# A change to a kernel

A Trainium2 kernel in raw Bass. Each change is traced through the code before it is run; then its result is given, and at the end why.

## The inputs

From the reference program:

~~~python
D_MODEL = 1024
BATCH = 1
SEQ = 512
DEPTH = 2
N_EVEN = (DEPTH + 1) // 2
N_ODD = DEPTH // 2
HG_HEADS = 4
HG_DK = 128
HG_DV = 128
HG_WIDTH = HG_HEADS * HG_DK
HG_CHUNK = 32
CV_CH = D_MODEL - HG_HEADS * HG_DV
CV_K = 31
IN_COLS = 4 * HG_WIDTH + 2 * CV_CH
POOL_WINDOWS = (2, 4, 8, 16)
POOL_GROUPS = len(POOL_WINDOWS)
POOL_CH = D_MODEL // POOL_GROUPS
MEM_LEN = 256
XA_HEADS = 4
XA_DH = D_MODEL // XA_HEADS
D_FF = -(-(8 * D_MODEL) // (3 * 256)) * 256
ALPHA = (2 * DEPTH) ** 0.25
BETA = (8 * DEPTH) ** -0.25
LN_EPS = 1e-5
RMS_EPS = 1e-6
N_A_LAYERS = DEPTH // 2
N_B_LAYERS = DEPTH - N_A_LAYERS
GLA_HEADS = 4
GLA_KEY_DIM = D_MODEL // 2
GLA_VAL_DIM = D_MODEL
GLA_HK = GLA_KEY_DIM // GLA_HEADS
GLA_HV = GLA_VAL_DIM // GLA_HEADS
GLA_GATE_RANK = 16
GLA_GATE_NORM = 16.0
GLA_CHUNK = 64
A_PROJ = 2 * GLA_KEY_DIM + 2 * GLA_VAL_DIM + GLA_GATE_RANK
SWA_HEAD_DIM = 64
SWA_Q_HEADS = D_MODEL // SWA_HEAD_DIM
SWA_GROUP = 8
SWA_KV_HEADS = SWA_Q_HEADS // SWA_GROUP
def setup_inputs(seed=0):
    out = dict(first_inputs(seed))
    for name, value in second_inputs(seed + 1).items():
        if name != "x":
            out[name + "_2"] = value
    return out
def setup_inputs(seed=0):
    import zlib
    import numpy as np
    out = dict(_drawn_inputs(seed))
    spreads = {}
    factors = {'lb_param': 4.502,
     'mem_ln_g': 8.0,
     'mem_ln_b': 3.469,
     'hg_norm_g': 8.0,
     'cv_b': 5.804,
     'cv_ln_g': 8.0,
     'cv_ln_b': 8.0,
     'pool_scale': 6.3,
     'a_onorm_2': 4.872,
     'kv_norm_2': 8.0,
     'b_sinks_2': 35.172,
     'ln_mlp_2': 3.784,
     'ln_final_2': 7.449}
    for name, (base, spread) in spreads.items():
        noise = np.random.default_rng([zlib.crc32(name.encode()), seed]).standard_normal(out[name].shape)
        drawn = base * np.exp(spread * noise) if base else spread * noise
        out[name] = __import__('jax').numpy.asarray(drawn.astype(out[name].dtype))
    for name, factor in factors.items():
        out[name] = (out[name] * factor).astype(out[name].dtype)
    return out
~~~

## The kernel

This version passes the check below. Parts that the changes do not touch are left out, as marked.

~~~python
import math
from contextlib import ExitStack
import numpy as np
import concourse.bass as bass
from concourse import mybir
F32 = mybir.dt.float32
F32R = mybir.dt.float32r
U32 = mybir.dt.uint32
ACT = mybir.ActivationFunctionType
ALU = mybir.AluOpType
AX = mybir.AxisListType
D, T, P = 1024, 512, 128
KT = D // P
TT = T // P
MEM = 256
MT = MEM // P
UNIT = 2048
# ... lines 18 to 31 left out
UNITS = {}
N_UNITS = 0
for _name, _n in STAGES:
    UNITS[_name] = N_UNITS
# ... lines 36 to 83 left out
FILL = {}
def plan_banks():
    used, full = [0] * 8, [0] * 8
    def fill(key, bank, unit=None):
        FILL[key] = (bank, used[bank], 0, unit, full[bank] + 1, 0)
        used[bank] += 1
        full[bank] += unit is None
    def loop(trips, units_per_trip, fills):
# ... lines 92 to 94 left out
        for key, b, unit in fills:
            FILL[key] = (b, u[b], per[b], unit, v[b] + 1, per_full[b] if unit is None else units_per_trip)
            u[b] += 1
            v[b] += unit is None
        for b in range(8):
            used[b] += trips * per[b]
            full[b] += trips * per_full[b]
# ... lines 102 to 104 left out
        fill((stage, j, 1), 2 * (n % 2) + 1, n)
    def pairs(stage, n):
        for j in range(n):
            pair(stage, j)
# ... lines 109 to 115 stand in the diff
        fill((name, "sq"), 7)
    def gla():
        for h in range(HEADS + 1):
            if h < HEADS:
# ... lines 120 to 127 left out
            for t in range(TT):
# ... lines 129 to 155 left out
        def step(h):
            if h < HEADS:
                fill((name, "s", h, 0), 4)
                fill((name, "s", h, 1), 5)
            if h >= 2:
                for d in range(2):
                    fill((name, "o", h - 2, d), 2 * (h % 2) + d)
            if 1 <= h <= HEADS:
                fill((name, "pT", h - 1, 0), 6)
                fill((name, "pT", h - 1, 1), 7)
# ... lines 166 to 205 left out
    norm("memn")
    pairs("g", 2), pairs("a1", 1), pairs("q", 2), token_pair("v", 0, TT)
    linear_attention("hg", HG_FILLER)
    norm("cvn")
    for l in range(2):
        if l == 0:
            pairs("mixo", 4)
# ... lines 213 to 219 stand in the diff
            pool_values(0)
            for g in range(4):
                if g < 3:
                    pool_values(g + 1)
                pool_means(g)
        norm(f"mixn{l}")
        if l == 0:
            pairs(FILLER["mixn0"], 2)
        else:
            token_pair(FILLER["mixn1"], 0, MT)
# ... lines 230 to 270 left out
FILLER = {"mixn0": "mk1a", "xan0": "mk1b", "ffnn0": "mv1a", "mixn1": "mv1b"}
SUMMED = 2
# ... lines 273 to 281 left out
class Tally:
    def __init__(self, eng, sem):
        self.eng, self.sem, self.n, self.i, self.per = eng, sem, 0, None, 0
    def step(self, ins):
        ins.then_inc(self.sem, 1)
        self.n += 1
        return self.n
    def wait(self, n=None):
        self.eng.wait_ge(self.sem, at(self.i, self.per, self.n if n is None else n))
# ... lines 291 to 296 left out
class Seen:
    def __init__(self, eng, sems):
        self.eng, self.sems, self.n = eng, sems, {}
    def next(self, name, k=1):
        self.n[name] = self.n.get(name, 0) + k
        self.eng.wait_ge(self.sems[name], self.n[name])
    def skip(self, name, k):
        self.n[name] = self.n.get(name, 0) + k
# ... lines 305 to 331 left out
def build(nc, x, mem, params, consts, table, w_gk2, sinks, w, out):
    scratch = nc.dram_tensor("rel_scratch", [16, 384], F32, kind="Internal").ap()
    with ExitStack() as ctx:
        def sb(stack, name, shape, dt=F32):
            return stack.enter_context(nc.sbuf_tensor(name, shape, dt))
        def new_sem(name):
            return ctx.enter_context(nc.semaphore(name))
# ... lines 339 to 351 left out
        act_steps, dve_steps, out_stored = new_sem("act_steps"), new_sem("dve_steps"), new_sem("out_stored")
# ... lines 353 to 355 left out
        ones = sb(ctx, "ones", [P, P])
# ... lines 357 to 374 left out
        xs = sb(ctx, "xs", [P, KT, T])
# ... lines 376 to 380 left out
        sum_x = sb(ctx, "sum_x", [P, T])
        sum_q = sb(ctx, "sum_q", [P, T])
        sq = sb(ctx, "sq", [P, 2, T])
        mean = sb(ctx, "mean", [P, T])
        rstd = sb(ctx, "rstd", [P, T])
# ... lines 386 to 404 left out
        keys, values = [mk, mk1], [mv, mv1]
# ... lines 406 to 457 left out
        def bank(key):
            return banks[FILL[key][0]]
        def wait_full(eng, key, i=None):
            b, _, _, unit, n, per = FILL[key]
            if unit is None:
                eng.wait_ge(bank_full[b], at(i, per, n))
            else:
                eng.wait_ge(unit_used, at(i, per, unit + 1))
        def wait_free(eng, key, i=None):
            b, n, per = FILL[key][:3]
            if n:
                eng.wait_ge(bank_free[b], at(i, per, n))
        def wait_drained(eng, key, i=None):
            b, n, per = FILL[key][:3]
            eng.wait_ge(bank_free[b], at(i, per, n + 1))
        def free(ins, key):
            ins.then_inc(bank_free[FILL[key][0]], 1)
# ... lines 475 to 478 left out
        def pair_keys(stage, n=4):
            return [(stage, j, m) for j in range(n) for m in range(2)]
        def last_down_keys(name):
            return [(name, "last", "d", m) for m in range(KT)]
# ... lines 483 to 486 left out
        def _(sp):
            def load(s, n):
                sp.dma_start(w_raw[:, s, :], w[n, :, :]).then_inc(raw_loaded[s], 16)
            sp.dma_start(xs[:, 0:2, :], x[:, 0:2, :]).then_inc(x_loaded[0], 16)
            half = UNIT // 2
            sp.dma_start(w_raw[:, 0, 0:half], w[0, :, 0:half]).then_inc(first_half_loaded, 16)
            sp.dma_start(xs[:, 2:4, :], x[:, 2:4, :]).then_inc(x_loaded[1], 16)
            sp.dma_start(w_raw[:, 0, half:], w[0, :, half:]).then_inc(raw_loaded[0], 16)
            for c in range(2, 4):
                sp.dma_start(xs[:, 2 * c:2 * c + 2, :], x[:, 2 * c:2 * c + 2, :]).then_inc(x_loaded[c], 16)
# ... lines 497 to 502 left out
            for k in range(KT):
                sp.wait_ge(sem["out_ready"], k + 1)
                sp.dma_start(out[:, k, :], xs[:, k, :]).then_inc(out_stored, 16)
            sp.wait_ge(out_stored, 16 * KT)
        @block.gpsimd
        def _(pool):
# ... lines 509 to 511 left out
            pool.memset(ones[:, :], 1.0).then_inc(ones_ready, 1)
# ... lines 513 to 542 left out
        def _(pe):
            seen = Seen(pe, sem)
            def mm(dst, a, b, start, stop):
                return pe.matmul(dst, a, b, start=start, stop=stop)
# ... lines 547 to 550 left out
            def full(ins, key):
                b, _, _, unit, _, _ = FILL[key]
                ins.then_inc(bank_full[b] if unit is None else unit_used, 1)
# ... lines 554 to 559 left out
            def feature_unit(stage, j, src=xtile, n=T, ready=None):
# ... lines 561 to 565 left out
                for k in range(KT):
                    if ready:
                        ready(k)
                    for m in range(2):
                        last = mm3(bank((stage, j, m))[:, 0:n], weights(c, k * 256 + m * P, P), src(k), k == 0, k == KT - 1)
                        if k == KT - 1:
                            full(last, (stage, j, m))
            def token_half(stage, p, half, src, tiles):
                c = UNITS[stage] + 2 * p + half
                pe.wait_ge(w_lo_ready, c + 1)
                for t in range(tiles):
                    key = (stage, p, t)
                    if half == 0:
                        wait_free(pe, key)
                    for k in range(KT // 2):
                        h, l = src(KT // 2 * half + k)
                        last = mm3(bank(key)[:, :], (h[:, t * P:(t + 1) * P], l[:, t * P:(t + 1) * P]),
                                   weights(c, k * T, T), half == 0 and k == 0, half == 1 and k == KT // 2 - 1)
                    if half == 1:
# ... lines 585 to 590 stand in the diff
                    wait_free(pe, mean_)
                    for k in range(tiles - SUMMED):
                        wait_tile(k)
                        mm(bank(mean_)[:, :], ones[:, :], x_at(k), k == 0, False)
                seen.next("sq_used", tiles - SUMMED - 1)
                if not all_tiles:
                    wait_free(pe, mean_)
                    mm(bank(mean_)[:, :], ones[:, :], sum_x[:, :], True, False)
                wait_free(pe, sq_)
                mm(bank(sq_)[:, :], ones[:, :], sum_q[:, :], True, False)
                for k in range(tiles - SUMMED, tiles):
# ... lines 602 to 606 left out
                seen.skip("sq_ready", tiles - SUMMED)
# ... lines 608 to 611 left out
            def xs_at(k):
                return xs[:, k, :]
            def residual_norm(name, keys_, all_tiles=False):
                layer_norm_sums(name, xs_at, lambda k: wait_drained(pe, keys_[k]), all_tiles=all_tiles)
            def rms_norm_sums(name):
                key = (name, "sq")
                seen.next("sq_used", KT - SUMMED - 1)
                wait_free(pe, key)
                mm(bank(key)[:, :], ones[:, :], sum_q[:, :], True, False)
                squares_of_last(key)
# ... lines 622 to 629 left out
            def linear_attention(name, chunk, q, k, states, kend, kpad, v_at, dv, filler):
# ... lines 631 to 633 left out
                def unit(j):
# ... lines 635 to 730 left out
            def cross_attention(l):
                name = f"xa{l}"
                def step(h):
                    if h < HEADS:
                        wait_drained(pe, (f"xq{l}", h, 1))
                        for g in range(2):
                            key = (name, "s", h, g)
                            wait_free(pe, key)
                            for t in range(2):
                                for d in range(2):
                                    f = 2 * h + d
                                    last = mm(bank(key)[:, t * MEM:(t + 1) * MEM],
                                              qf[:, f, (2 * g + t) * P:(2 * g + t + 1) * P], keys[l][:, f, :], d == 0, d == 1)
                            full(last, key)
                    if h >= 2:
                        g = h - 2
                        if l == 1 and g == 0:
                            wait_drained(pe, ("mv1b", 0, 1))
                        if h >= HEADS:
                            out_tiles(l, range(2 * (h - HEADS), 2 * (h - HEADS) + 2))
                        for mt in range(MT):
                            wait_drained(pe, (name, "pT", g, mt))
                        for d in range(2):
                            key = (name, "o", g, d)
                            wait_free(pe, key)
                            for mt in range(MT):
                                v = mt * D + g * 2 * P + d * P
                                last = mm(bank(key)[:, :], values[l][:, v:v + P], pT[:, g % 2, mt, :], mt == 0, mt == 1)
                            full(last, key)
                    if 1 <= h <= HEADS:
                        g = h - 1
                        seen.next("p_ready")
                        for mt in range(MT):
                            key = (name, "pT", g, mt)
                            wait_free(pe, key)
                            for t in range(TT):
                                last = pe.transpose(bank(key)[:, t * P:(t + 1) * P],
                                                    pr[:, g % 2, t, mt * P:(mt + 1) * P], ident[:, :])
                            full(last, key)
                return step
            def chunks(name, ready):
                U, base, gate = UNITS[name], chunk_base[name], gated[name]
# ... lines 773 to 865 left out
            def pool_values(g):
# ... lines 867 to 869 left out
                for half in range(2):
                    wait_free(pe, ("pool", "z", g, half))
# ... lines 872 to 882 left out
            def pool_means(g):
                for half in range(2):
                    wait_drained(pe, ("pool", "z", g, half))
                for m in range(2):
                    key = ("pool", 0, 2 * g + m)
                    wait_free(pe, key)
                    for t in range(TT):
                        last = mm(bank(key)[:, t * P:(t + 1) * P], zt[:, g, t, m * P:(m + 1) * P],
                                  window[:, 1 if t == 0 else 0, g, 0:P], True, t == 0)
                        if t:
                            last = mm(bank(key)[:, t * P:t * P + BAND - P], zt[:, g, t - 1, m * P:(m + 1) * P],
                                      window[:, 0, g, P:BAND], False, True)
                    full(last, key)
            for l in range(2):
                filler(FILLER[f"mixn{l}"])
# ... lines 898 to 900 left out
                for j in range(1, 4):
                    feature_unit(f"xo{l}", j)
                residual_norm(f"xan{l}", pair_keys(f"xo{l}"))
# ... lines 904 to 910 stand in the diff
                    pe.wait_ge(window_loaded, 16)
                    for g in range(4):
# ... lines 913 to 919 stand in the diff
            def first_queries(k):
                if k == 0:
                    pe.wait_ge(w_lo_ready, c + 2)
                    for m in range(2):
                        wait_free(pe, ("gq", 0, m))
                for m in range(2):
                    last = mm3(bank(("gq", 0, m))[:, :], weights(c + 1, k * 256 + m * P, P), xtile(k), k == 0, k == KT - 1)
                    if k == KT - 1:
                        full(last, ("gq", 0, m))
# ... lines 929 to 961 left out
            def tile_and_sums(name):
                def ready(k):
                    tile_ready(k)
                    if k == 2:
                        rms_norm_sums(name)
# ... lines 967 to 970 left out
            def bias_tile(m):
                wait_free(pe, ("bias", m))
                full(mm(bank(("bias", m))[:, :], flip[:, :], sf[:, m * T:(m + 1) * T], True, True), ("bias", m))
# ... lines 974 to 980 stand in the diff
            feature_unit("sk", 0, ytile, ready=kv_ready)
            for m in range(2, 8):
                bias_tile(m)
# ... lines 984 to 988 left out
            full(last, ("sv", 0, 0))
            qv = sf[:, :].rearrange("p (k t) -> p k t", k=KT)
            def swa(it):
# ... lines 992 to 995 left out
                if it < SWA_ITEMS:
                    hp, nn = it // 2, it % 2
                    if nn == 0:
                        wait_drained(pe, ("sq", hp // 2, hp % 2))
                    keys_ = [("swa", "s", it, j) for j in range(2)]
                    for j in range(2):
                        wait_free(pe, keys_[j])
# ... lines 1003 to 1013 left out
                    half_unit("sq", 1 + it // 4, it // 2 % 2, range(4 * (it % 2), 4 * (it % 2) + 4), xtile)
# ... lines 1015 to 1061 left out
            feature_unit("sq", 0, ready=tile_ready)
            wait_drained(pe, ("sv", 0, 0))
            wait_free(pe, ("svT", 0))
            for t in range(TT):
                a = slice(t * P, (t + 1) * P)
                last = pe.transpose(bank(("svT", 0))[:, a], vf[:, a], ident[:, :])
            full(last, ("svT", 0))
            for it in range(SWA_ITEMS + 2):
                swa(it)
            half_unit("so", 0, 1, range(0, 7), ytile)
            half_unit("so", 0, 0, range(7, 8), ytile, head_ready)
            half_unit("so", 0, 1, range(7, 8), ytile)
# ... lines 1074 to 1080 stand in the diff
            steps = Tally(act, act_steps)
            def give(ins, name):
                ins.then_inc(sem[name], 1)
            def split_hi(c, i=None, per=0):
                if c >= N_UNITS:
                    return
                act.wait_ge(raw_loaded[c % 2], at(i, 8 * per, 16 * (c // 2 + 1)))
                if c >= 2:
                    act.wait_ge(unit_used, at(i, per, c - 1))
                act.activation(w_hi[:, c % 2, :], w_raw[:, c % 2, :], ACT.Copy).then_inc(w_hi_ready, 1)
            def drain(key, dst, src, func=ACT.Copy, i=None, **kw):
                wait_full(act, key, i)
                free(act.activation(dst, src, func, **kw), key)
            def drain_pair(stage, j, dst, n=T, func=ACT.Copy, **kw):
                for m in range(2):
                    drain((stage, j, m), dst(m), bank((stage, j, m))[:, 0:n], func, **kw)
            def high(k, src, scale=None, dst=None):
                kw = {} if scale is None else {"scale": scale}
                give(act.activation((xh if dst is None else dst)[:, k, :], src, ACT.Copy, **kw), "x_hi")
            def square(k, src):
                if k == 2 or k >= 4:
                    seen.next("sq_used")
                give(act.activation(sq[:, k % 2, :], src, ACT.Square), "sq_ready")
            def inverse_root(dst, name):
                steps.step(act.activation(dst, dst, ACT.Ln))
                steps.wait()
                give(act.activation(dst, dst, ACT.Exp, scale=-0.5), name)
            def mean_stats(name, n, count=T, split=None):
                if split:
# ... lines 1110 to 1117 stand in the diff
                wait_drained(act, (name, "sq"))
                inverse_root(rstd[:, :], "rstd_ready")
            def apply_norm(param, l, then, n, stage=None, between=None):
                def copy_out(j):
                    if stage[:2] == "mk":
                        f = 4 * "ab".index(stage[3]) + 2 * j
                        drain_pair(stage, j, lambda m: mk1[:, f + m, :], MEM)
                    else:
                        f = 512 * "ab".index(stage[3])
                        for t in range(MT * j):
                            drain((stage, 0, t), mv1[:, t * D + f:t * D + f + T], bank((stage, 0, t))[:, :])
                for k in range(KT):
                    if stage is None:
                        if k == 4 and n is not None:
# ... lines 1132 to 1140 stand in the diff
                    then(k)
            def behind(name):
                if name == "ffnn1":
                    return UNITS["gq"]
                return UNITS[FILLER[name]] + 1 if name in FILLER else None
# ... lines 1146 to 1149 left out
            def high_of_xs(k):
                own_xn()
                high(k, xs[:, k, :])
            def residual(keys, c0, n_units, norm, n=D, first=0, gain=None):
                for j in range(n_units):
                    if j >= first:
                        split_hi(c0 + j + 1)
                    for m in range(2):
                        k = 2 * j + m
                        wait_drained(act, keys[k])
# ... lines 1160 to 1170 left out
            def chunks(name, final_squares=True):
                U, base, gate = UNITS[name], chunk_base[name], gated[name]
# ... lines 1173 to 1192 left out
                def down(c, i=None):
                    split_hi(c + 1, i, per)
# ... lines 1195 to 1200 left out
                    down(c + 2 * k_ + 1, i)
                c += trips * per
                if not gate:
                    up("late", c, 2 * trips + 1)
# ... lines 1205 to 1210 stand in the diff
            def linear_attention(name, chunk, b_, eb, kend, kpad, scale, dv, out_tile, filler, last_values, before_last=None):
                def prepare(h):
                    if h == 0:
                        seen.next("b_ready", HEADS)
# ... lines 1215 to 1217 left out
                    give(act.activation(eb[:, :], b_[:, h, :], ACT.Exp, scale=scale), "eb_ready")
                    give(act.activation(kend[:, :], b_[:, h, :], ACT.Exp, scale=-scale), "eb_ready")
                def unit(j):
# ... lines 1221 to 1283 left out
                def step(h):
                    if h >= 2:
                        key = (name, "pT", h - 2, 0)
                        drain(key, pT[:, h % 2, 0, :], bank(key)[:, :])
                    if h < HEADS:
                        seen.next("rowmax_ready")
                        for t in range(TT):
                            key = (name, "s", h, t // 2)
                            last = act.activation(pr[:, h % 2, t, :], bank(key)[:, (t % 2) * MEM:(t % 2 + 1) * MEM], ACT.Exp,
                                                  bias=rmax[:, h % 2, t:t + 1], accum_out=rsum[:, h % 2, t:t + 1])
                            if t % 2:
                                free(last, key)
                    if h >= 2:
                        for d in range(2):
                            key = (name, "o", h - 2, d)
                            wait_full(act, key)
                            high(2 * (h - 2) + d, bank(key)[:, :])
# ... lines 1301 to 1304 left out
            for half in range(2):
                a = slice(half * UNIT // 2, (half + 1) * UNIT // 2)
                act.wait_ge(raw_loaded[0] if half else first_half_loaded, 16)
                act.activation(w_hi[:, 0, a], w_raw[:, 0, a], ACT.Copy).then_inc(w_hi_ready if half else sem["first_hi"], 1)
# ... lines 1309 to 1315 left out
            U = UNITS["ag0"]
# ... lines 1317 to 1346 left out
            steps.wait()
# ... lines 1348 to 1352 left out
            def values_out():
                for t in range(TT):
                    drain(("v", 0, t), hv[:, t, :], bank(("v", 0, t))[:, :])
            split_hi(UNITS["v"] + 1)
            split_hi(UNITS["v"] + 2)
# ... lines 1358 to 1361 left out
            linear_attention("hg", 32, hb, heb, henb, kend_hg, 1.0, 1, lambda h, d: hq[:, h, :], HG_FILLER,
                             values_out, conv_squares)
            mean_stats("cvn", 512)
            for k in range(4):
                seen.next("zn_ready")
# ... lines 1367 to 1375 stand in the diff
                queries_ahead(lambda j: j and split_hi(UNITS[f"xq{l}"] + j + 1),
                              lambda j: drain_pair(f"xq{l}", j, lambda m: qf[:, 2 * j + m, :], scale=0.0625),
                              cross_attention(l), HEADS + 2)
                residual(pair_keys(f"xo{l}"), UNITS[f"xo{l}"], 4, f"xan{l}")
                stage = FILLER.get(f"xan{l}")
# ... lines 1381 to 1387 stand in the diff
                    seen.skip("tile_ready", POOL_TILES)
                    def values_out(g):
                        for half in range(2):
                            key = ("pool", "z", g, half)
                            drain(key, zt[:, g, 2 * half:2 * half + 2, :],
                                  bank(key)[:, :].rearrange("p (t n) -> p t n", t=2))
                    def scaled(k):
                        seen.next("tile_ready")
                        give(act.activation(xs[:, k, :], xs[:, k, :], ACT.Copy, scale=ALPHA), "scaled")
                    def pool_square(k):
                        wait_drained(act, ("pool", 0, k))
                        square(k, xs[:, k, :])
                    def between(k, copy_out):
                        if k == 2:
# ... lines 1402 to 1426 stand in the diff
                own_xn()
                high(k, xs[:, k, :], col("mix2_g0", k))
                square(k, xs[:, k, :])
            apply_norm("ffn", 1, first_rms, None)
            split_hi(UNITS["gq"] + 1)
            rms_stats("r0")
            split_hi(UNITS["gq"] + 2)
            for h in range(HEADS):
                z = gb[:, h, :]
                wait_drained(act, ("gkz", h))
                t = sq[:, h % 2, :]
# ... lines 1438 to 1440 left out
                steps.wait()
                steps.step(act.activation(t, t, ACT.Exp, scale=-1.0))
                steps.wait()
# ... lines 1444 to 1454 left out
            def gated_values_out(p):
                for t in range(TT):
                    key = ("gv", p, t)
                    drain(key, gv[:, t, p * T:(p + 1) * T], bank(key)[:, :], scale=rtok[:, t:t + 1])
# ... lines 1459 to 1471 left out
            def drain_bias(m):
                key = ("bias", m)
                drain(key, bias[:, 2 * m:2 * m + 2, :], bank(key)[:, :].rearrange("p (h k) -> p h k", h=2), scale=-1.0)
# ... lines 1475 to 1520 left out
        def _(dve):
# ... lines 1522 to 1524 left out
            def give(ins, name):
                ins.then_inc(sem[name], 1)
                made[name] = made.get(name, 0) + 1
            def own(name):
                dve.wait_ge(sem[name], made[name])
            def split_lo(c, i=None, per=0):
                if c >= N_UNITS:
                    return
                dve.wait_ge(w_hi_ready, at(i, per, c + 1))
                dve.tensor_tensor(w_lo[:, c % 2, :], w_raw[:, c % 2, :], w_hi[:, c % 2, :].bitcast(F32), ALU.subtract)\
                   .then_inc(w_lo_ready, 1)
            def rest(k, src, gain=None, hi=None, lo=None):
                h, l = (xh if hi is None else hi)[:, k, :].bitcast(F32), (xl if lo is None else lo)[:, k, :]
                seen.next("x_hi")
# ... lines 1539 to 1557 stand in the diff
            def residual(keys, c0, n_units, has_mean, alpha=None, first=0):
                for j in range(n_units):
                    if j >= first:
                        split_lo(c0 + j + 1)
                    for m in range(2):
                        k = 2 * j + m
                        add(k, keys[k], alpha)
                        sums_behind(k, keys, has_mean)
            def sums_behind(k, keys, has_mean):
                last = KT - SUMMED - 1
                for j in (k - 1, k) if k == last else (k - 1,):
                    if 1 <= j and k <= last:
                        wait_drained(dve, keys[j])
                        add_to_sums(j, has_mean, xs_at)
            def add(k, key, alpha=None, i=None):
                wait_full(dve, key, i)
                if alpha is None:
                    free(dve.tensor_tensor(xs[:, k, :], xs[:, k, :], bank(key)[:, :], ALU.add), key)
                else:
                    free(dve.scalar_tensor_tensor(xs[:, k, :], xs[:, k, :], alpha, bank(key)[:, :], ALU.mult, ALU.add), key)
# ... lines 1578 to 1584 stand in the diff
                give(dve.tensor_scalar(r, r, 0.0, LN_EPS, ALU.max, ALU.add), "var_ready")
# ... lines 1586 to 1618 stand in the diff
                give(rest(k, xs[:, k, :]), "tile_ready")
            def scale_residual():
                for k in range(KT):
                    last = dve.tensor_scalar(xs[:, k, :], xs[:, k, :], ALPHA, None, ALU.mult)
                steps.step(last)
                steps.wait()
            def late_rest(gain, l):
                for k in range(KT):
                    give(rest(k, xs[:, k, :], col(f"{gain}_g{l}", k)), "tile_ready")
            def chunks(name, has_mean):
                U, base, gate = UNITS[name], chunk_base[name], gated[name]
                hid, hh, hl = (fh, fhh, fhl) if gate else (mh, mhh, mhl)
# ... lines 1631 to 1633 left out
                def up(tag, c, chunk, i=None):
# ... lines 1635 to 1648 left out
                    if not gate:
                        for m in range(2):
                            h = hid[:, chunk % 2, m, :]
                            wait_drained(dve, (name, tag, "u", m), i)
                            dve.scalar_tensor_tensor(h, h, 0.0, h, ALU.max, ALU.mult).then_inc(sem["hf_ready"], 1)
# ... lines 1654 to 1671 left out
                if not gate:
                    up("late", c, 2 * trips + 1)
                    down("late", c + k_)
                    c += k_ + 1
# ... lines 1676 to 1682 stand in the diff
                for j in range(TAPS):
                    for m in range(2):
                        ct = 2 * pair + m
                        a, u = cacc[:, ct, :], cu[:, m, j:j + T]
                        wj = col("cv_w", ct * TAPS + j)
                        if j == 0:
                            ins = dve.tensor_scalar(a, u, wj, col("cv_b", ct), ALU.mult, ALU.add)
                        else:
                            dve.wait_ge(dve_steps, done[m])
                            ins = dve.scalar_tensor_tensor(a, u, wj, a, ALU.mult, ALU.add)
# ... lines 1693 to 1702 left out
            def linear_attention(name, chunk, q, k, b_, eb, kend, mask, states, dv, out_tile, gate_at, gain_at, filler, after_first=None, before_last=None):
# ... lines 1704 to 1707 left out
                def prepare(h):
# ... lines 1709 to 1713 left out
                    steps.wait()
# ... lines 1715 to 1717 left out
                def unit(j):
# ... lines 1719 to 1721 left out
                def state_steps(h, t):
# ... lines 1723 to 1726 left out
                    for c in range(n):
# ... lines 1728 to 1734 left out
                        else:
                            ins = dve.scalar_tensor_tensor(to, states[:, (i % slots) * w_:(i % slots + 1) * w_],
# ... lines 1737 to 1740 left out
                        else:
                            steps.step(ins)
                            steps.wait()
                def normed(h):
                    seen.next("rstd_ready")
                    for d in range(dv):
                        o = out_tile(h, d)
                        steps.step(dve.tensor_tensor(o, o, rstd[:, :], ALU.mult))
                        steps.wait()
# ... lines 1750 to 1796 left out
            def cross_attention(l):
                name = f"xa{l}"
                def step(h, unit=None):
                    if 2 <= h < HEADS + 2:
                        key = (name, "pT", h - 2, 1)
                        wait_full(dve, key)
                        free(dve.tensor_copy(pT[:, h % 2, 1, :], bank(key)[:, :]), key)
                    if 1 <= h <= HEADS:
                        g = h - 1
                        wait_drained(dve, (name, "s", g, 1))
                        wait_drained(dve, (name, "s", g, 0))
                        steps.step(dve.reciprocal(rinv[:, g % 2, :], rsum[:, g % 2, :]))
                        steps.wait()
                        for t in range(TT):
                            p_ = pr[:, g % 2, t, :]
                            last = dve.tensor_scalar(p_, p_, rinv[:, g % 2, t:t + 1], None, ALU.mult)
                        give(last, "p_ready")
                    if unit is not None:
                        split_lo(unit)
                    if h < HEADS:
                        for g in range(2):
                            key = (name, "s", h, g)
                            wait_full(dve, key)
                            m = rmax[:, h % 2, 2 * g:2 * g + 2]
                            last = dve.reduce_max(m, bank(key)[:, :].rearrange("p (t n) -> p t n", t=2), AX.X)
                        steps.step(last)
                        steps.wait()
                        m = rmax[:, h % 2, :]
                        give(dve.tensor_scalar(m, m, -1.0, None, ALU.mult), "rowmax_ready")
                    if h >= 3:
                        for d in range(2):
                            key = (name, "o", h - 3, d)
                            wait_full(dve, key)
                            free(rest(2 * (h - 3) + d, bank(key)[:, :]), key)
# ... lines 1831 to 1848 left out
            steps.wait()
            steps.step(dve.tensor_tensor(lbm[:, :], lbm[:, :], lbp[:, 2, :], ALU.max))
            steps.wait()
# ... lines 1852 to 1854 left out
            steps.wait()
            steps.step(dve.tensor_tensor(lbm[:, :], lbm[:, :], lbs[:, 2, :], ALU.add))
            steps.wait()
            steps.step(dve.reciprocal(lbm[:, :], lbm[:, :]))
            steps.wait()
            steps.step(dve.tensor_tensor(lb0[:, :], lbs[:, 0, :], lbm[:, :], ALU.mult))
            steps.wait()
# ... lines 1862 to 1886 left out
            for j in range(2):
                split_lo(UNITS["g"] + j + 1)
                taps(9)
                for m in range(2):
# ... lines 1891 to 1893 left out
                    free(dve.tensor_tensor(hg[:, h, :], hg[:, h, :], bank(key)[:, :], ALU.mult), key)
            split_lo(UNITS["a1"] + 1)
            variance("memn", D, MEM)
            taps(99)
            own("conv_ready")
            conv_input("a1", "ag1", cacc[:, 2:4, :])
# ... lines 1900 to 1906 stand in the diff
            split_lo(UNITS["q"] + 2)
            taps(12)
            seen.next("memn_ready")
            give(dve.tensor_tensor(meml[:, :, :], mk[:, :, :], memh[:, :, :].bitcast(F32), ALU.subtract), "mem_ready")
            split_lo(UNITS["v"] + 1)
            dve.memset(sum_x[:, :], 0.0)
            dve.wait_ge(scan32_loaded, 16)
            for h in range(HEADS):
                seen.next("logf_ready")
                give(dve.tensor_tensor_scan(hb[:, h, :], sum_q[:, :], hb[:, h, :], 0.0, ALU.mult, ALU.add), "b_ready")
            taps(4)
            split_lo(UNITS["v"] + 2)
# ... lines 1919 to 1929 left out
            split_lo(UNITS["mixo"] + 1)
            normalise("cvn", 512, lambda k: cacc[:, k, :], 4, lambda k: give(rest(4 + k, cacc[:, k, :]), "tile_ready"))
            residual(pair_keys("mixo"), UNITS["mixo"], 4, True, ALPHA, first=1)
            for l in range(2):
                stage = FILLER[f"mixn{l}"]
                normalise(f"mixn{l}", D, xs_at, KT, rest_of_xs, UNITS[stage], stage)
                step = cross_attention(l)
                split_lo(UNITS[f"xq{l}"] + 2)
                for h in range(HEADS + 3):
                    step(h, UNITS[f"xq{l}"] + 3 + h if h < 2 else None)
                residual(pair_keys(f"xo{l}"), UNITS[f"xo{l}"], 4, True, ALPHA)
                stage = FILLER.get(f"xan{l}")
# ... lines 1942 to 1955 stand in the diff
                add_to_sums(k, False, xs_at)
            normalise("ffnn1", D, xs_at, KT, first_rms, UNITS["glr"], split_behind=2)
            split_lo(UNITS["gq"] + 1)
            mean_square(("r0", "sq"), D)
# ... lines 1960 to 1962 left out
            free(dve.tensor_tensor(glow, bank(key)[:, :], rstd[:, :], ALU.mult), key)
            for j in range(2):
                if j == 1:
                    split_lo(UNITS["gq"] + 2)
# ... lines 1967 to 2035 left out
            steps.wait()
            for m in range(8):
                wait_drained(dve, ("bias", m))
            def swa(it):
                if 1 <= it <= SWA_ITEMS:
                    g = it - 1
                    for j in range(2):
# ... lines 2043 to 2045 left out
                        steps.wait()
                        steps.step(dve.reciprocal(d_, d_))
                        steps.wait()
# ... lines 2049 to 2168 left out
~~~

## The check

Each version is built for the chip and then run in the instruction-level simulator with its race detector on. The run must end, and the outputs must be finite and agree with the reference within bounds. A version can fail by a data race, a semaphore race, a deadlock, NaN or inf, wrong values, a read of memory that it has not written, or a refusal by the build. The simulator fills memory that was never written with NaN and refuses most reads of bytes that still belong to an earlier tile.

## Change 1, to the kernel above

~~~diff
--- before.py
+++ after.py
@@ -109,7 +109,7 @@
     def token_pair(stage, p, tiles):
         n = UNITS[stage] + 2 * p + 1
         for t in range(tiles):
-            fill((stage, p, t), t if tiles == TT else 2 * (p % 2) + t, n if t == tiles - 1 else None)
+            fill((stage, p, t), t if tiles == TT else 2 * (n % 2) + t, n if t == tiles - 1 else None)
     def norm(name, has_mean=True):
         if has_mean:
             fill((name, "mean"), 6)
@@ -213,7 +213,7 @@
         else:
             def pool_values(g):
                 for half in range(2):
-                    fill(("pool", "z", g, half), 2 * ((g + 1) % 2) + half, UNITS["pool"] if 2 * g + half == KT - 1 else None)
+                    fill(("pool", "z", g, half), 2 * ((g + UNITS["pool"]) % 2) + half, UNITS["pool"] if 2 * g + half == KT - 1 else None)
             def pool_means(g):
                 for m in (2 * g, 2 * g + 1):
                     fill(("pool", 0, m), (6 + m) % 4 + 4)
@@ -585,6 +585,27 @@
                         full(last, key)
                 if half == 0:
                     last.then_inc(unit_used, 1)
+            def late_norm_sums(name, keys_, has_mean=True):
+                mean_, sq_ = (name, "mean"), (name, "sq")
+                def tile_sum(k):
+                    wait_drained(pe, keys_[k])
+                    return mm(bank(mean_)[:, :], ones[:, :], xs[:, k, :], k == KT - 2, k == KT - 1)
+                def square_of(k):
+                    seen.next("sq_ready")
+                    return mm(bank(sq_)[:, :], ones[:, :], sq[:, k % 2, :], k == KT - 2, k == KT - 1)
+                seen.skip("sq_ready", KT - SUMMED)
+                if has_mean:
+                    wait_free(pe, mean_)
+                    tile_sum(KT - 2)
+                wait_free(pe, sq_)
+                square_of(KT - 2)
+                seen.next("sq_used", KT - SUMMED - 1)
+                if has_mean:
+                    mm(bank(mean_)[:, :], ones[:, :], sum_x[:, :], False, False)
+                mm(bank(sq_)[:, :], ones[:, :], sum_q[:, :], False, False)
+                if has_mean:
+                    full(tile_sum(KT - 1), mean_)
+                full(square_of(KT - 1), sq_)
             def layer_norm_sums(name, x_at, wait_tile, tiles=KT, all_tiles=False):
                 mean_, sq_ = (name, "mean"), (name, "sq")
                 if all_tiles:
@@ -904,7 +925,7 @@
                 if l == 0:
                     filler(FILLER["xan0"])
                 chunks(f"ffn{l}", tile_ready)
-                residual_norm(f"ffnn{l}", last_down_keys(f"ffn{l}"))
+                late_norm_sums(f"ffnn{l}", last_down_keys(f"ffn{l}"))
                 if l == 0:
                     filler(FILLER["ffnn0"])
                     pool_values(0)
@@ -913,7 +934,7 @@
                         if g < 3:
                             pool_values(g + 1)
                         pool_means(g)
-                    residual_norm("mixn1", [("pool", 0, m) for m in range(KT)])
+                    late_norm_sums("mixn1", [("pool", 0, m) for m in range(KT)])
             c = UNITS["glr"]
             pe.wait_ge(w_lo_ready, c + 1)
             wait_free(pe, ("glr", 0, 0))
@@ -974,7 +995,7 @@
             def kv_ready(k):
                 tile_ready(k)
                 if k == 3:
-                    rms_norm_sums("r2")
+                    late_norm_sums("r2", None, False)
             bias_tile(0)
             bias_tile(1)
             ytile = lambda k: (yh[:, k, :], yl[:, k, :])
@@ -1074,7 +1095,7 @@
             for j in range(1, 4):
                 feature_unit("so", j, ytile)
             chunks("mlp1", tile_and_sums("r3"))
-            rms_norm_sums("fin")
+            late_norm_sums("fin", None, False)
         @block.scalar
         def _(act):
             seen = Seen(act, sem)
@@ -1110,8 +1131,13 @@
                     split_hi(split)
                 key = (name, "mean")
                 wait_full(act, key)
-                give(act.activation(mean[:, 0:count], bank(key)[:, 0:count], ACT.Copy, scale=1.0 / n), "mean_ready")
-                free(act.activation(rstd[:, 0:count], bank(key)[:, 0:count], ACT.Square, scale=1.0 / n), key)
+                if name == "memn":
+                    act.activation(mean[:, 0:count], bank(key)[:, 0:count], ACT.Copy, scale=1.0 / n)
+                mean_square = act.activation(rstd[:, 0:count], bank(key)[:, 0:count], ACT.Square, scale=1.0 / n)
+                if name == "memn":
+                    free(mean_square, key)
+                else:
+                    give(mean_square, "mean_ready")
                 seen.next("var_ready")
                 inverse_root(rstd[:, 0:count], "rstd_ready")
             def rms_stats(name):
@@ -1132,9 +1158,9 @@
                             split_hi(n + 1)
                     elif between:
                         between(k, copy_out)
-                    elif k in (1, 4):
-                        copy_out(k // 3)
-                        split_hi(n + 2 + k // 3)
+                    elif k in (2, 6):
+                        copy_out(k // 4)
+                        split_hi(n + 2 + k // 4)
                     seen.next("zn_ready")
                     give(act.activation(xs[:, k, :], xs[:, k, :], ACT.Identity, scale=col(f"{param}_g{l}", k),
                                         bias=col(f"{param}_b{l}", k)), "xn_ready")
@@ -1205,6 +1231,8 @@
                     down(c + k_)
                     c += k_ + 1
                 down(c)
+                if gate:
+                    act.preload_act_table_set("natural_log_exp_and_others")
                 for k in range(KT):
                     wait_drained(act, (name, "last", "d", k))
                     square(k, xs[:, k, :])
@@ -1367,9 +1395,9 @@
                 steps.step(act.activation(cacc[:, k, :], cacc[:, k, :], ACT.Silu, scale=col("cv_g", k), bias=col("cv_lb", k)))
                 steps.wait()
                 high(4 + k, cacc[:, k, :])
+            act.preload_act_table_set("natural_log_exp_and_others")
             residual(pair_keys("mixo"), UNITS["mixo"], 4, None, first=1)
             for l in range(2):
-                act.preload_act_table_set("natural_log_exp_and_others")
                 mean_stats(f"mixn{l}", D, split=behind(f"mixn{l}"))
                 stage = FILLER[f"mixn{l}"]
                 apply_norm("mix", l, high_of_xs, UNITS[stage], stage)
@@ -1381,7 +1409,6 @@
                 apply_norm("xa", l, high_of_xs, UNITS[stage or f"ffn{l}"], stage)
                 act.preload_act_table_set("silu_and_others")
                 chunks(f"ffn{l}")
-                act.preload_act_table_set("natural_log_exp_and_others")
                 mean_stats(f"ffnn{l}", D, split=behind(f"ffnn{l}"))
                 if l == 0:
                     n = UNITS[FILLER["ffnn0"]] + 2
@@ -1402,25 +1429,21 @@
                             split_hi(n)
                         if k == 4:
                             copy_out(1)
+                        if k == 6:
                             values_out(0)
-                        if k == 6:
-                            values_out(1)
                     apply_norm("ffn", 0, high_of_xs, n - 2, FILLER["ffnn0"], between)
-                    split_hi(n + 1)
-                    scaled(0)
-                    scaled(1)
-                    values_out(2)
-                    scaled(2)
-                    scaled(3)
+                    values_out(1)
+                    for k in range(4):
+                        scaled(k)
                     pool_square(0)
                     pool_square(1)
-                    values_out(3)
-                    scaled(4)
-                    scaled(5)
+                    split_hi(n + 1)
+                    values_out(2)
                     pool_square(2)
                     pool_square(3)
-                    scaled(6)
-                    scaled(7)
+                    values_out(3)
+                    for k in range(4, KT):
+                        scaled(k)
                     for k in range(4, KT):
                         pool_square(k)
             def first_rms(k):
@@ -1539,19 +1562,35 @@
                 if gain is None:
                     return dve.tensor_tensor(l, src, h, ALU.subtract)
                 return dve.scalar_tensor_tensor(l, src, gain, h, ALU.mult, ALU.subtract)
-            def add_to_sums(k, has_mean, x_at, tiles=KT):
-                if k == 0 or k >= tiles - SUMMED:
-                    return
+            def add_to_sum_x(k, x_at):
+                if k > 1:
+                    dve.wait_ge(dve_steps, sum_step[0])
+                sum_step[0] = steps.step(dve.tensor_tensor(sum_x[:, :], x_at(0) if k == 1 else sum_x[:, :], x_at(k), ALU.add))
+            def add_to_sum_q(k, tiles=KT):
                 seen.next("sq_ready", 2 if k == 1 else 1)
-                if has_mean:
-                    if k > 1:
-                        dve.wait_ge(dve_steps, sum_step[0])
-                    sum_step[0] = steps.step(dve.tensor_tensor(sum_x[:, :], x_at(0) if k == 1 else sum_x[:, :], x_at(k), ALU.add))
                 if k > 1:
                     own("sq_used")
                 give(dve.tensor_tensor(sum_q[:, :], sq[:, 0, :] if k == 1 else sum_q[:, :], sq[:, k % 2, :], ALU.add), "sq_used")
                 if k == tiles - SUMMED - 1:
                     seen.skip("sq_ready", SUMMED)
+            def add_to_sums(k, has_mean, x_at, tiles=KT):
+                if k == 0 or k >= tiles - SUMMED:
+                    return
+                if has_mean:
+                    add_to_sum_x(k, x_at)
+                add_to_sum_q(k, tiles)
+            def sums_between(k, keys, has_mean):
+                if 2 <= k <= 4:
+                    wait_drained(dve, keys[k - 1])
+                    add_to_sums(k - 1, has_mean, xs_at)
+                if k == 5:
+                    add_to_sum_q(4)
+                if k == 6:
+                    if has_mean:
+                        for j in (4, 5):
+                            wait_drained(dve, keys[j])
+                            add_to_sum_x(j, xs_at)
+                    add_to_sum_q(5)
             sum_step = [0]
             def xs_at(k):
                 return xs[:, k, :]
@@ -1578,7 +1617,10 @@
             def variance(name, n, count=T):
                 key = (name, "sq")
                 wait_full(dve, key)
-                wait_drained(dve, (name, "mean"))
+                if name == "memn":
+                    wait_drained(dve, (name, "mean"))
+                else:
+                    seen.next("mean_ready")
                 r = rstd[:, 0:count]
                 free(dve.scalar_tensor_tensor(r, bank(key)[:, 0:count], 1.0 / n, r, ALU.mult, ALU.subtract), key)
                 wait_drained(dve, key)
@@ -1586,33 +1628,39 @@
             def mean_square(key, n):
                 wait_full(dve, key)
                 free(dve.tensor_scalar(rstd[:, :], bank(key)[:, :], 1.0 / n, RMS_EPS, ALU.mult, ALU.add), key)
-            def normalise(name, n, x_at, tiles, then, unit=None, stage=None, split_behind=None, split_ahead=None):
+            def normalise(name, n, x_at, tiles, then, unit=None, stage=None, split_behind=None):
                 centred = {}
                 def centre(k):
-                    centred[k] = steps.step(dve.tensor_tensor(x_at(k), x_at(k), mean[:, :], ALU.subtract))
-                seen.next("mean_ready")
+                    if k == tiles - 1:
+                        free(dve.scalar_tensor_tensor(x_at(k), bank(key)[:, :], -1.0 / n, x_at(k), ALU.mult, ALU.add), key)
+                    else:
+                        centred[k] = steps.step(dve.scalar_tensor_tensor(x_at(k), bank(key)[:, :], -1.0 / n, x_at(k),
+                                                                         ALU.mult, ALU.add))
+                key = (name, "mean")
+                if stage:
+                    split_lo(unit + 1)
+                wait_full(dve, key)
                 centre(0)
                 variance(name, n)
                 for k in range(1, 4):
                     centre(k)
-                if stage:
-                    split_lo(unit + 1)
                 seen.next("rstd_ready")
                 for k in range(tiles):
-                    if stage and k == 2 and split_ahead is None:
-                        split_lo(unit + 2)
-                    steps.wait(centred[k])
+                    if k == tiles - 1:
+                        wait_drained(dve, key)
+                    else:
+                        steps.wait(centred[k])
                     give(dve.tensor_tensor(x_at(k), x_at(k), rstd[:, :], ALU.mult), "zn_ready")
                     if k + 4 < tiles:
                         centre(k + 4)
-                    if k == split_ahead:
-                        split_lo(unit + 2)
                     if k:
                         then(k - 1)
+                    if stage and k == 2:
+                        split_lo(unit + 2)
                     if k == split_behind:
                         split_lo(unit + 1)
                 then(tiles - 1)
-                if unit is not None and split_behind is None:
+                if unit is not None and split_behind is None and name != "ffnn0":
                     split_lo(unit + 3 if stage else unit + 1)
             def rest_of_xs(k):
                 seen.skip("xn_ready", 1)
@@ -1676,7 +1724,7 @@
                 keys = last_down_keys(name)
                 for k in range(KT):
                     add(k, keys[k])
-                    sums_behind(k, keys, has_mean)
+                    sums_between(k, keys, has_mean)
                 split_lo(c + 1)
             def conv_taps(pair):
                 done = [0, 0]
@@ -1900,7 +1948,6 @@
             conv["it"] = conv_taps(1)
             split_lo(UNITS["q"] + 1)
             seen.next("rstd_ready")
-            seen.next("mean_ready")
             steps.step(dve.tensor_tensor(mk[:, :, :], mk[:, :, :], mean[:, 0:MEM].unsqueeze(1).broadcast_to([P, KT, MEM]), ALU.subtract))
             steps.wait()
             give(dve.tensor_tensor(mk[:, :, :], mk[:, :, :], rstd[:, 0:MEM].unsqueeze(1).broadcast_to([P, KT, MEM]), ALU.mult), "memz_ready")
@@ -1942,14 +1989,16 @@
                 normalise(f"xan{l}", D, xs_at, KT, rest_of_xs, UNITS[stage or f"ffn{l}"], stage)
                 chunks(f"ffn{l}", True)
                 if l == 0:
-                    normalise("ffnn0", D, xs_at, KT, rest_of_xs, UNITS[FILLER["ffnn0"]], FILLER["ffnn0"], split_ahead=3)
+                    normalise("ffnn0", D, xs_at, KT, rest_of_xs, UNITS[FILLER["ffnn0"]], FILLER["ffnn0"])
                     keys = [("pool", 0, m) for m in range(KT)]
                     for k in range(KT):
                         seen.next("scaled")
                         wait_full(dve, keys[k])
                         free(dve.scalar_tensor_tensor(xs[:, k, :], bank(keys[k])[:, :], col("pool_s", k), xs[:, k, :],
                                                       ALU.mult, ALU.add), keys[k])
-                        sums_behind(k, keys, True)
+                        sums_between(k, keys, True)
+                        if k == 3:
+                            split_lo(UNITS["mv1b"])
             def first_rms(k):
                 seen.skip("xn_ready", 1)
                 give(rest(k, xs[:, k, :], col("mix2_g0", k)), "tile_ready")
~~~

### Trace

1. Hunks in order.
- `token_pair`: bank for two-tile pairs from `n % 2`, not `p % 2`.
- `pool_values` plan: bank parity from `UNITS["pool"]`.
- New PE `late_norm_sums`: banks 6 and 7; `sq_ready`, `sq_used`, `sum_x`, `sum_q`.
- ACT `mean_stats`: `mean` written only for `memn`; otherwise the Square gives `mean_ready` and frees nothing.
- `apply_norm`: copies at k = 2, 6.
- Table preloads moved.
- ACT `between` and pool section reordered.
- DVE sums split; new `sums_between`.
- DVE `variance`, `normalise`: centring reads bank 6; `split_lo` moved.
- `chunks` uses `sums_between`; `memn` wait on `mean_ready` removed; `split_lo(UNITS["mv1b"])` in the pool loop.

2. Do two engines read the mean bank together? ACT: `wait_full(act, key)`, then `act.activation(rstd[:, 0:count], bank(key)[:, 0:count], ACT.Square, ...)`. DVE in `normalise`: `wait_full(dve, key)`, then `centre(0)`, which reads `bank(key)[:, :]`. Both wait on the same value of `bank_full[6]`. The first wait tying DVE to the Square is `seen.next("mean_ready")` inside `variance`, which comes after `centre(0)`. ACT has no wait on DVE before the Square. Both reads cover 128 partitions and 512 columns of bank 6, first at `cvn`, then at every later layer norm. The Trainium skill's page "PSUM — Partial Sum Buffer" states that any two engines on one bank and quadrant at once collide, a ScalarE read with a VectorE read included, with wrong data returned. The printed old code keeps such reads apart: the old centre reads SBUF `mean`, and `cross_attention` has ACT wait on `rowmax_ready` after DVE's reads of the score banks. This pair is unordered on every schedule. Centres 1 and onward follow `mean_ready` and are ordered.

3. Counts on bank 6. Each non-`memn` fill gets one `free`, from `centre(tiles - 1)`. For `cvn` (tiles 4) that is `centre(3)` in `range(1, 4)`; for 8 tiles it is `centre(7)` at k = 3. The last tile's scale waits `wait_drained(dve, key)`. `mean_ready`: ACT gives one per non-`memn` norm and `variance` takes one; `memn` gives none and both of its takes are gone. `memn` frees from the Square, which follows the Copy on ACT's strict FIFO queue, and `variance` waits for it. The counts balance. `scalar_tensor_tensor` has one PSUM input, and x − sum/n equals the old centring.

4. PSUM groups in `late_norm_sums`. Bank 6: `tile_sum(6)` start, `sum_x` neither, `tile_sum(7)` stop. Bank 7 likewise with `sq[:, 0]`, `sum_q`, `sq[:, 1]`. One start per bank and full-width writes, so the sums cover tiles 0 to 7. `sq_ready` moves 6 + 1 + 1 = 8, `sq_used` 5, matching the old counts.

5. Is `sum_x` complete when PE reads it? PE waits `seen.next("sq_used", 5)`. In `sums_between` at k = 6, `add_to_sum_x(5)` is directly followed by `add_to_sum_q(5)`, whose completion is the fifth `sq_used`. No wait lies on the `sum_x` step itself, only in-order execution on DVE's FIFO datapath. The old `add_to_sums` had the same two instructions adjacent, `sum_x` first, so this adds no new gap. For `add_to_sums`, `sum_x` now comes before the `sq_ready` wait; in `sums_between` and `sums_behind` a `wait_drained(dve, keys[j])` covers its inputs.

6. Does the `sq` ring stay safe? ACT waits `sq_used` at k = 2 (1), 4 (2), 5 (3), 6 (4), 7 (5). DVE issues q1, q2, q3 at k = 2, 3, 4, q4 at k = 5, q5 at k = 6. Square 6 overwrites slot 0 after q4 read it; square 7 overwrites slot 1 after q5. PE reads square 6 on `sq_ready` 7, which needs q4, issued at DVE k = 5, independent of PE. Square 7 needs `add(7)`, after q5 in DVE order. No cycle in `chunks`.

7. Pool loop, DVE against ACT. ACT order: `values_out(1)`, `scaled(0..3)`, squares 0, 1, `split_hi(n + 1)`, `values_out(2)`, squares 2, 3, `values_out(3)`, `scaled(4..7)`, squares 4 to 7. DVE k = 2 needs `pool_means(1)`, which PE issues after `pool_values(2)`; that waits for the banks of z0, freed by `values_out(0)` at k = 6 of `apply_norm`. `pool_means(2)` follows `pool_values(3)` and needs `values_out(2)`; `values_out(2)` needs `pool_values(2)`, issued after `pool_means(0)`. DVE k = 3 needs `sq_ready` 3 (square 2): it waits add 2 and q1, both at DVE k = 2. DVE k = 4 needs `scaled(4)`, after square 3, which needs add 3 only. `values_out(3)` needs `unit_used` from `pool_values(3)`, issued after `pool_means(1)`. Means 4 to 7 reuse banks 6, 7, 4, 5 after adds 0 to 3. The chain resolves.

8. Weight splits around `ffnn0`. With U the first `mv1a` unit: `split_lo(U + 1)` at the top, `split_lo(U + 2)` at k = 2 after `then(1)`, and U + 3 at pool k = 3. ACT's `split_hi(n + 1)` with n = U + 2 is U + 3, between squares 1 and 2; DVE passes U + 3 as `UNITS["mv1b"]`, which fits `pool` being one unit between them; `STAGES` is left out. `split_hi(U + 3)` waits `unit_used` ≥ U + 2, met after the filler. DVE reaches its wait after q2, so ACT is already past the split. `split_hi(n)` sits at `between` k = 2 after a line left out; ACT there needs `zn_ready` 2, DVE's `split_lo(U + 2)` waits for it after `zn` 2. In order.

9. Early `split_lo(unit + 1)` in `normalise` now precedes `variance`. ACT's matching `split_hi(split)` opens `mean_stats`, from `behind(name)` = `UNITS[FILLER[name]] + 1`, before any wait on `var_ready`. It waits `unit_used` ≥ unit, which precedes the norm sums on PE. For `mixn1`, q5 is issued before `normalise`. Closed by that order.

10. `apply_norm` at k = 2, 6: `copy_out(0)`, `split_hi(n + 2)`; `copy_out(1)`, `split_hi(n + 3)`. DVE `split_lo(unit + 2)` at k = 2 follows `then(1)`, which needs ACT's `high(1)`, issued before ACT's k = 2. `split_lo(unit + 3)` follows `then(7)`. For the `mv` stage `range(MT * j)` drains both tiles at j = 1. Each wait is reachable.

11. Bank plan. `token_pair` with two tiles takes banks 2(n % 2) + t; `FILL` derives counts in plan order, and readers go through the same keys. The parity of the units is in lines left out, so overlap with z0's banks cannot be computed; `copy_out(1)` at k = 4 precedes `values_out(0)` at k = 6 either way. The moved preloads touch no data; ACT's `chunks` lines holding `silu` use precede the one moved into `chunks`.

12. Weighing. Counts, slots and split order close in steps 3 to 11. The one open finding is step 2: `centre(0)` on DVE and the Square on ACT read bank 6 after the same `wait_full`, with `mean_ready` arriving only later. It is structural and first met at `cvn`. Whether the race detector counts a read against a read of one bank, the Trainium skill does not say, which leaves room for a pass. The forecast is a PSUM bank conflict.

Verdict before the run: it fails with a data race (chance of passing: 36 in 100).

### Result

The version failed with a data race.

~~~text
PsumBankConflict: PSUM bank conflict (core 0): Activation READ(bank6) and the earlier DVE READ(bank6) both use PSUM bank 6, partitions 0-31, and nothing orders them: the earlier instruction is DVE instruction #288 and engine Activation is only synchronized with DVE instructions through #285.
Prior Instruction I-9814 : DVE TensorScalarPtr wait:S[bank_full6]>=6 out=[dt.float32@cacc_set:[[2048, 128], [1, 512]]] in=[dt.float32@bank6_set:[[512, 128], [1, 512]], -0.001953125, dt.float32@cacc_set:[[2048, 128], [1, 512]]] op0=AluOpType.mult reverse0=False op1=AluOpType.add reverse1=False apply_transpose=False is_tensor_scalar_addr=False is_scalar_tensor_tensor=True is_tensor_tensor_scan=False negate_second_output=False  update:S[dve_steps]++1
Current Instruction I-7637 : ACT Activation wait:S[bank_full6]>=6 out=[dt.float32@rstd_set:[[512, 128], [1, 512]]] in=[dt.float32@bank6_set:[[512, 128], [1, 512]], 0, 0.001953125, 0] func=ActivationFunctionType.Square  update:S[mean_ready]++1
~~~

## Trying a fix

Step 2 found this. The earlier DVE read, `cacc` with -0.001953125, is `centre(0)` of `cvn`; the Activation read is the Square with 0.001953125, both after `bank_full6` >= 6. Taking `mean_ready` before `centre(0)`, instead of inside `variance`, orders every centre of every norm.

~~~diff
--- before.py
+++ after.py
@@ -1620,6 +1620,4 @@
                 if name == "memn":
                     wait_drained(dve, (name, "mean"))
-                else:
-                    seen.next("mean_ready")
                 r = rstd[:, 0:count]
                 free(dve.scalar_tensor_tensor(r, bank(key)[:, 0:count], 1.0 / n, r, ALU.mult, ALU.subtract), key)
@@ -1641,4 +1639,5 @@
                     split_lo(unit + 1)
                 wait_full(dve, key)
+                seen.next("mean_ready")
                 centre(0)
                 variance(name, n)
~~~

The Square gives `mean_ready` on completion, so its read of bank 6 ends before `centre(0)` begins. `variance` follows on the same engine, so `rstd` stays covered, and each norm still takes one count. The Square needs nothing from `centre(0)`, so no cycle arises. The remaining risk is a later fault that the stop at `cvn` hid, in the pool order or the bank plan, whose lines are partly left out; it weighs moderately. Chance of passing: 77 in 100.

The patched version passed the check.

The run confirms the order by `mean_ready` and that `variance` can go without its own take; it was not run on a chip. The patch cures the fault. It gives up only the unordered start of `centre(0)` beside the Square; the retained `wait_full(dve, key)` adds no order. "each norm still takes one count" is false for `memn`, which neither gives nor takes `mean_ready`. No other printed place needs mending.

## Why change 1 failed

The rule: two engines may not access one PSUM bank and quadrant unordered, even when both only read. The Trainium skill's page "PSUM — Partial Sum Buffer" gives it; on a chip such an overlap raises `PSUM_COLLISION` and mostly returns wrong data. This version on a chip: not run. Before the change DVE centred from SBUF `mean` and did not read the norm's mean fill; its pool adds read other fills of that bank.

The trace in hindsight. Step 2 decided it, with the right pair, bank and first norm.

Step 3 is false in "both of its takes are gone": `memn` had one take of `mean_ready`; its `variance` used `wait_drained`. Step 8 is false in "after a line left out": `split_hi(n)` directly follows `if k == 2:`.

Steps 4 (old counts), 8 (`STAGES`) and 11 (unit parity, `silu` lines) rested on left-out lines. Step 5 closed on the old code doing the same.

The message settles step 12's doubt: the detector counts a read against a read. The trace named no second fault, and none showed. The patched version keeps the lines of steps 4 to 8, 10 and 11, which clears them in the simulator only.

To carry over. When a change moves a read from an SBUF copy to the PSUM bank itself, list every other engine's access to that bank and quadrant that could overlap the new read, and check for each pair that one of the two waits, directly or through other engines' waits, on the other's completion, whichever comes first. A shared wait on the bank being full orders both readers behind the matmul, not against each other.
